# A change to a kernel

A Trainium2 kernel in Tile for eight cores. Each change is traced through the code before it is run; then its result is given, and at the end why.

## The inputs

From the reference program:

~~~python
D_MODEL = 1024
BATCH = 1
SEQ = 1024
DEPTH = 1
CTX_LEN = 256
GRID_W = 64
D_MIX = D_MODEL
D_CONV = D_MIX // 2
D_RWKV = D_MIX - D_CONV
RWKV_HEAD = 64
RWKV_HEADS = D_RWKV // RWKV_HEAD
W_LORA = 64
A_LORA = 64
G_LORA = 128
N_DIR = 2
D_FF = ((8 * D_MODEL // 3 + 127) // 128) * 128
PROJ = 3 * D_CONV + 3 * D_RWKV + W_LORA + A_LORA + G_LORA
RMS_EPS = 1e-6
GN_EPS = 64e-5
DECAY_SCALE = math.exp(-0.5)
kernel_name = "hybrid_conv_rwkv7_convffn_dit"
_drawn_inputs = setup_float32
def setup_float32(seed: int = 0) -> dict:
    key = jax.random.key(0)
    ks = jax.random.split(key, 32)
    L, D = DEPTH, D_MODEL
    def nrm(k, shape, s):
        return jax.random.normal(k, shape, jnp.float32) * s
    return {
        "x": nrm(ks[0], (BATCH, SEQ, D), 1.0),
        "c": nrm(ks[1], (BATCH, D), 1.0),
        "ctx": nrm(ks[2], (BATCH, CTX_LEN, D), 1.0),
        "c_ctx": nrm(ks[3], (D,), 1.0),
        "ada_w": nrm(ks[4], (L, D, 6 * D), 0.5 * D ** -0.5),
        "ada_b": nrm(ks[5], (L, 6 * D), 0.01),
        "norm1_g": 1.0 + nrm(ks[6], (L, D), 0.1),
        "norm2_g": 1.0 + nrm(ks[7], (L, D), 0.1),
        "w_in": nrm(ks[8], (L, D, PROJ), D ** -0.5),
        "conv_a_w": nrm(ks[9], (L, 3, D_CONV), 3 ** -0.5),
        "rw_w0": nrm(ks[10], (L, N_DIR, D_RWKV), 0.5),
        "rw_w_up": nrm(ks[11], (L, N_DIR, W_LORA, D_RWKV), 0.5 * W_LORA ** -0.5),
        "rw_a0": nrm(ks[12], (L, N_DIR, D_RWKV), 0.5),
        "rw_a_up": nrm(ks[13], (L, N_DIR, A_LORA, D_RWKV), 0.5 * A_LORA ** -0.5),
        "rw_k_k": 0.85 + nrm(ks[14], (L, D_RWKV), 0.05),
        "rw_k_a": 1.0 + nrm(ks[15], (L, D_RWKV), 0.05),
        "rw_r_k": nrm(ks[16], (L, RWKV_HEADS, RWKV_HEAD), 0.1),
        "rw_g_up": nrm(ks[17], (L, G_LORA, D_RWKV), G_LORA ** -0.5),
        "rw_ln_g": 1.0 + nrm(ks[18], (L, D_RWKV), 0.1),
        "rw_ln_b": nrm(ks[19], (L, D_RWKV), 0.01),
        "w_out": nrm(ks[20], (L, D_MIX, D), D_MIX ** -0.5),
        "ffn_w_up": nrm(ks[21], (L, D, 2 * D_FF), D ** -0.5),
        "ffn_conv_w": nrm(ks[22], (L, 3, 3, D_FF), 1.0 / 3.0),
        "ffn_conv_b": nrm(ks[23], (L, D_FF), 0.01),
        "ffn_w_down": nrm(ks[24], (L, D_FF, D), D_FF ** -0.5),
        "final_g": 1.0 + nrm(ks[25], (D,), 0.1),
    }
def setup_float32(seed=0):
    import zlib
    import numpy as np
    out = dict(_drawn_inputs(seed))
    spreads = {}
    factors = {'ctx': 8.0,
     'c_ctx': 8.0,
     'ada_b': 3.781,
     'rw_w0': 2.974,
     'rw_w_up': 7.774,
     'rw_k_k': 56.182,
     'rw_k_a': 8.0,
     'rw_ln_g': 5.422,
     'rw_ln_b': 58.955,
     'ffn_conv_b': 33.278}
    for name, (base, spread) in spreads.items():
        noise = np.random.default_rng([zlib.crc32(name.encode()), seed]).standard_normal(out[name].shape)
        drawn = base * np.exp(spread * noise) if base else spread * noise
        out[name] = __import__('jax').numpy.asarray(drawn.astype(out[name].dtype))
    for name, factor in factors.items():
        out[name] = (out[name] * factor).astype(out[name].dtype)
    return out
def setup_inputs():
    return {k: jnp.asarray(v).astype(jnp.bfloat16) for k, v in setup_float32(0).items()}
~~~

## The kernel

This version passes the check below. Parts that the changes do not touch are left out, as marked.

~~~python
import numpy as np
import ml_dtypes
import concourse.bass as bass
import concourse.tile as tile
from concourse.libnrt import PhysicalAddress, get_dma_mask_from_physical, logical_to_physical_core_id
from concourse import mybir
from concourse.kernels.custom_comms.mesh import tile_mesh_allgather_device, tile_mesh_alltoall_device
AX = ("core_a", "core_b", "hbm")
BF = mybir.dt.bfloat16
F32 = mybir.dt.float32
AF = mybir.ActivationFunctionType
OP = mybir.AluOpType
X = mybir.AxisListType.X
GROUPS = [list(range(8))]
C = float(np.exp(-0.5))
NT = 10
FF = 352
FT = [(0, 128), (128, 128), (256, 96)]
def input_shard_spec():
    s = (None, None, AX)
    return {
        "ada_w": s, "ada_b": (None, AX), "conv_a_w": s,
        "rw_w0": s, "rw_w_up": (None, None, None, AX), "rw_a0": s, "rw_a_up": (None, None, None, AX),
        "rw_k_k": (None, AX), "rw_k_a": (None, AX), "rw_r_k": (None, AX, None), "rw_g_up": s,
        "rw_ln_g": (None, AX), "rw_ln_b": (None, AX),
        "ffn_conv_w": (None, None, None, AX), "ffn_conv_b": (None, AX),
    }
# ... lines 28 to 32 left out
    def put(name, a):
        where[name] = (sum(p.shape[1] for p in parts), a.shape[1])
        parts.append(a.astype(np.float32))
# ... lines 36 to 52 left out
def kernel(tc, ins, outs):
    nc = tc.nc
    V, A, P, G, SP = nc.vector, nc.scalar, nc.tensor, nc.gpsimd, nc.sync
# ... lines 56 to 59 left out
    def act(o, i, func=AF.Identity, bias=0.0, scale=1.0, **kw):
        A.activation(out=o, in_=i, func=func, bias=bias, scale=scale, **kw)
    from contextlib import ExitStack
    es = ExitStack()
    pp = es.enter_context(tc.tile_pool(name="pp", bufs=1))
    ps = es.enter_context(tc.psum_pool(name="ps", bufs=5))
    pscan = es.enter_context(tc.psum_pool(name="pscan", bufs=1))
    pacc = es.enter_context(tc.psum_pool(name="pacc", bufs=2))
    cst = pp.tile([128, cst_np.shape[1]], BF, name="cst")
    def K(name):
        o, n = where[name]
        return cst[:, o:o + n]
    def psum(shape, dt=F32, name="ps"):
        return ps.tile(shape, dt, name=name, tag="ps")
    ET = mybir.EngineType
    esB = ExitStack()
    pB = esB.enter_context(tc.tile_pool(name="pB", bufs=1))
    esA = ExitStack()
    pA = esA.enter_context(tc.tile_pool(name="pA", bufs=1))
    esX = ExitStack()
    pX = esX.enter_context(tc.tile_pool(name="pX", bufs=1))
    mhalf = pp.tile([128, 16], F32, name="mhalf")
    def rsqrt(o, i, n):
        return G.tensor_tensor(out=o, in0=i, in1=mhalf[:, 0:n], op=OP.pow)
    front = tc.manual_schedule(engines={ET.Pool, ET.DVE, ET.Activation, ET.SP, ET.PE})
    front.__enter__()
    crow = pX.tile([32, 128], BF, name="crow")
    A.dma_start(out=crow[0:8, :], in_=ins["c"][0, :].rearrange("(k p) -> k p", p=128))
    A.dma_start(out=crow[8:16, :], in_=ins["c_ctx"][:].rearrange("(k p) -> k p", p=128))
    A.dma_start(out=cst[:, 0:256], in_=cst_dram[:, 0:256])
    A.dma_start(out=crow[16:24, :], in_=ins["norm1_g"][0, :].rearrange("(k p) -> k p", p=128))
    A.dma_start(out=crow[24:32, :], in_=ins["norm2_g"][0, :].rearrange("(k p) -> k p", p=128))
    aw = pX.tile([128, 8, 768], BF, name="aw")
# ... lines 93 to 95 left out
    ab = pX.tile([128, 768], BF, name="ab")
    V.memset(ab[:], 0.0)
    A.dma_start(out=ab[0:1, :], in_=ins["ada_b"][0:1, :])
    xr = []
    def load_x(t):
        xt = pX.tile([128, 1024], BF, name=f"xt{t}")
        src = ins["ctx"][0, t * 128:(t + 1) * 128, :] if t < 2 else ins["x"][0, (t - 2) * 128:(t - 1) * 128, :]
        xr.append(xt)
        return SP.dma_start(out=xt[:], in_=src)
# ... lines 105 to 107 left out
    wup = pp.tile([128, 128], BF, name="wup")
    aup = pp.tile([128, 128], BF, name="aup")
    w0row = pp.tile([128, 128], BF, name="w0row")
# ... lines 111 to 113 left out
    up = pB.tile([128, 1026], BF, name="up")
    G.memset(up[:, 0:1], 0.0)
    G.memset(up[:, 1025:1026], 0.0)
    AR = pB.tile([128, 2, 1280], BF, name="AR")
    pc = psum([128, 32], BF, name="pc")
    P.transpose(pc[:], crow[:], K("ident")[0:32, 0:32])
    sg0 = pX.tile([128, 16], F32, name="sg0")
    act(sg0[:], pc[:, 0:16], AF.Tanh, scale=0.5)
    ct = pp.tile([128, 32], BF, name="ct")
    V.tensor_copy(out=ct[:], in_=pc[:])
    n1, n2 = ct[:, 16:24], ct[:, 24:32]
    sc2 = pX.tile([128, 2, 8], BF, name="sc2")
    chalf = pX.tile([128, 16], F32, name="chalf")
    V.tensor_scalar(out=chalf[:], in0=pc[:, 0:16], scalar1=0.5, scalar2=None, op0=OP.mult)
    V.scalar_tensor_tensor(out=sc2[:].rearrange("p v k -> p (v k)"), in0=sg0[:], scalar=1.0, in1=chalf[:], op0=OP.add, op1=OP.mult)
# ... lines 129 to 134 left out
    mc = pp.tile([128, 12], F32, name="mc")
    mall = pp.tile([128, 8, 12], F32, name="mall")
    mcol = mall[:].rearrange("p r (j v) -> p (r j) v", v=2)
    s1 = pp.tile([128, 8, 2], F32, name="s1")
    s2 = pp.tile([128, 8], F32, name="s2")
    V.tensor_copy(out=mc[:], in_=pmc[:].rearrange("p j v -> p (j v)"))
    tile_mesh_allgather_device(tc, mall[:], mc[:], "R p f -> S p R f", replica_groups=GROUPS)
    sent = pp.tile([128, 1], F32, name="sent")
    sent_i = G.memset(sent[:], 0.0)
    gate_i = load_x(6)
    tc.add_manual_dep(gate_i.ins, sent_i.ins.name, mybir.DependencyInfo(mybir.DependencyClass.Sync, mybir.DependencyReason.DATA), reason="exchange first")
    for t in range(7, 10):
        load_x(t)
    win = pA.tile([128, 8, 640], BF, name="win")
    wsrc = ins["w_in"][0, :, :].rearrange("(k p) c -> p k c", p=128)
    def load_w(j, blk):
        SP.dma_start(out=win[:, :, j * 64:(j + 1) * 64], in_=wsrc[:, :, bass.ds(pid * 64 + blk * 512, 64)])
# ... lines 152 to 154 left out
    def dup(name, src):
        t = pp.tile([128, 1], BF, name=name)
        for h in (0, 1):
            SP.dma_start(out=t[h * 64:(h + 1) * 64, :], in_=src)
        return t
    a0 = pp.tile([128, 1], BF, name="a0")
# ... lines 161 to 172 left out
    gup = pp.tile([128, 64], BF, name="gup")
    SP.dma_start(out=gup[:], in_=ins["rw_g_up"][0, :, :])
    lng = pp.tile([128, 64], BF, name="lng")
    lnb = pp.tile([128, 64], BF, name="lnb")
    SP.dma_start(out=lng[:], in_=ins["rw_ln_g"][0:1, :].to_broadcast([128, 64]))
    SP.dma_start(out=lnb[:], in_=ins["rw_ln_b"][0:1, :].to_broadcast([128, 64]))
    cw = pp.tile([128, 3], BF, name="cw")
    SP.dma_start(out=cw[64:128, :], in_=ins["conv_a_w"][0, :, :].rearrange("k c -> c k"))
    fcw = pp.tile([128, 3, 9], BF, name="fcw")
    fcb = pp.tile([128, 3], BF, name="fcb")
# ... lines 183 to 185 left out
    wo = pp.tile([128, 8, 1024], BF, name="wo")
# ... lines 187 to 189 left out
    wf = pp.tile([128, 8, 704], BF, name="wf")
# ... lines 191 to 193 left out
    xo = pp.tile([128, 1024], BF, name="xo")
    SP.dma_start(out=xo[:], in_=ins["x"][0, bass.ds(pid * 128, 128), :])
    fg = pp.tile([128, 1024], BF, name="fg")
    SP.dma_start(out=fg[:], in_=ins["final_g"][:].unsqueeze(0).to_broadcast([128, 1024]))
    h_t = pA.tile([128, 8, 1280], BF, name="h_t")
    ta = pA.tile([128, 1280], BF, name="ta")
    kkr = pA.tile([128, 1280], BF, name="kkr")
    sq = pA.tile([128, 1280], BF, name="sq")
    k2 = pB.tile([128, 1280], BF, name="k2")
    vcx = pB.tile([128, 1280], BF, name="vcx")
    r2 = pB.tile([128, 1280], BF, name="r2")
    ss = pp.tile([128, 16], F32, name="ss")
    rs = pp.tile([128, 16], F32, name="rs")
    V.memset(ss[:], 1.0)
    CH = [(0, 256), (256, 512), (768, 512)]
    TG = [(0, 2), (2, 4), (6, 4)]
    fl = lambda t_: t_[:].rearrange("p a b -> p (a b)")
    lo, hi = slice(0, 64), slice(64, 128)
    def square(t):
        if t in (3, 6):
            junk = pX.tile([128, 1024], BF, name="junkv", tag="junkv")
            V.scalar_tensor_tensor(out=junk[:], in0=xr[t][:], scalar=1.0, in1=xr[t][:], op0=OP.mult, op1=OP.mult, accum_out=ss[:, t:t + 1])
        else:
            junk = pX.tile([128, 1024], BF, name="junk", tag="junk")
            act(junk[:], xr[t][:], AF.Square, accum_out=ss[:, t:t + 1])
    def roots(t0, n=2):
        V.tensor_scalar(out=rs[:, t0:t0 + n], in0=ss[:, t0:t0 + n], scalar1=1.0 / 1024, scalar2=1e-6, op0=OP.mult, op1=OP.add)
        rsqrt(rs[:, t0:t0 + n], rs[:, t0:t0 + n], n)
    xns = {}
    def scale(t0):
        for t in (t0, t0 + 1):
            xns[t] = pX.tile([128, 1024], BF, name="xn", tag="xn", bufs=4)
            V.tensor_scalar(out=xns[t][:], in0=xr[t][:], scalar1=rs[:, t:t + 1], scalar2=None, op0=OP.mult)
    def turn(t0, bnk, per, i0):
        for t in (t0, t0 + 1):
            i = i0 + t - t0
            for k in range(8):
                P.transpose(bnk[k // per][:, k % per, i * 128:(i + 1) * 128], xns[t][:, k * 128:(k + 1) * 128], K("ident"))
    def modulate(bnk, per, o, n, a, ks, on_act):
        for k in ks:
            hv, pv_ = h_t[:, k, o:o + n], bnk[k // per][:, k % per, :]
            if k in on_act:
                act(hv, pv_, AF.Identity, scale=s1[:, k, a:a + 1], bias=mcol[:, k, a:a + 1])
            else:
                V.tensor_scalar(out=hv, in0=pv_, scalar1=s1[:, k, a:a + 1], scalar2=mcol[:, k, a:a + 1], op0=OP.mult, op1=OP.add)
    def bank(pool, tag, per, n):
        return pool.tile([128, per, n], BF, name="pt", tag=tag)
    def proj(col, ch, pool=None, ks=range(8), p=None):
        o, n = ch
        if p is None:
            p = pool.tile([128, n], F32, name="pj", tag="pS") if pool else psum([128, n], name="pj")
        for k in ks:
            P.matmul(p[:], lhsT=win[:, k, col * 128:(col + 1) * 128], rhs=h_t[:, k, o:o + n], start=k == 0, stop=k == 7)
        return p
    def proj_wa(ch):
        cs = slice(ch[0], ch[0] + ch[1])
        p = proj(3, ch)
        act(ta[lo, cs], p[lo, :], AF.Tanh)
        V.tensor_copy(out=ta[hi, cs], in_=p[hi, :])
    def proj_rk(ch):
        cs = slice(ch[0], ch[0] + ch[1])
        p = proj(0, ch)
        A.copy(out=k2[hi, cs], in_=p[hi, :])
        V.tensor_copy(out=k2[lo, cs], in_=p[hi, :])
        if ch[0]:
            A.copy(out=r2[lo, cs], in_=p[lo, :])
        def rest(late=False):
            V.tensor_scalar(out=kkr[:, cs], in0=k2[:, cs], scalar1=kk_w[:], scalar2=None, op0=OP.mult)
            V.tensor_tensor(out=sq[:, cs], in0=kkr[:, cs], in1=kkr[:, cs], op=OP.mult)
            r2_ = lambda: V.tensor_copy(out=r2[hi, cs], in_=p[lo, :])
            if ch[0]:
                r2_()
        return rest
    def proj_v(ch):
        p = proj(1, ch)
        A.copy(out=vcx[:, ch[0]:ch[0] + ch[1]], in_=p[:])
    for t in (0, 1, 2, 4, 5, 7, 8, 9):
        square(t)
# ... lines 272 to 278 left out
        V.scalar_tensor_tensor(out=s1[:, :, a], in0=mcol[:, 8:16, a], scalar=1.0, in1=n1, op0=OP.add, op1=OP.mult)
    scale(2)
    b1 = [bank(ps, "ps", 2, 512) for _ in range(3)] + [bank(pscan, "pS", 2, 512)]
    turn(2, b1, 2, 0)
    modulate(b0, 4, 0, 256, 1, range(3), ())
# ... lines 284 to 288 left out
    roots(6)
    proj_wa(CH[0])
    scale(6)
    b2 = [bank(pacc, "acc", 4, 256) for _ in range(2)]
    modulate(b1, 2, 256, 512, 0, range(8), (4, 5, 6, 7))
    roots(8)
    keys0 = proj_rk(CH[0])
    turn(6, b2, 4, 0)
    scale(8)
    proj_v(CH[0])
    modulate(b2, 4, 768, 256, 0, range(8), (4, 5, 6, 7))
    proj_wa(CH[1])
    keys1 = proj_rk(CH[1])
    b3 = [bank(ps, "ps", 4, 256) for _ in range(2)]
    turn(8, b3, 4, 0)
    modulate(b3, 4, 1024, 256, 0, range(8), (5, 6, 7))
    keys0()
    keys1()
    proj_v(CH[1])
    V.scalar_tensor_tensor(out=s2[:], in0=mcol[:, 32:40, 0], scalar=1.0, in1=n2, op0=OP.add, op1=OP.mult)
    bm = pB.tile([128, NT, 2, 2, 64], BF, name="bm")
    vm = pB.tile([128, NT, 2, 64], BF, name="vm")
    T = pB.tile([128, 2, NT, 128], BF, name="T")
    rkp = pB.tile([128, 1024], BF, name="rkp")
# ... lines 313 to 317 left out
        G.tensor_copy(out=T[:, d], in_=K("ident").unsqueeze(1).to_broadcast([128, NT, 128]))
    gdr = nc.dram_tensor("gate_rows", [2, 1024], F32)
    gb = []
    for i in (0, 1):
        SP.dma_start(out=gdr[i, :].rearrange("(k p) -> p k", p=128), in_=mcol[:, 16 + 24 * i:24 + 24 * i, 0])
        g = pp.tile([128, 1024], F32, name=f"gb{i}")
        SP.dma_start(out=g[:], in_=gdr[i:i + 1, :].to_broadcast([128, 1024]))
        gb.append(g)
    esX.close()
    esE = ExitStack()
    pE = esE.enter_context(tc.tile_pool(name="pE", bufs=1, reuse_waits="tile"))
    fd = pp.tile([128, 1, 9, 128], BF, name="fd")
    gp = pp.tile([128, 3, 18, 66], BF, name="gp")
    ac = [pp.tile([128, 8, 128], BF, name=f"ac{j}") for j in range(3)]
    fcw32 = pp.tile([128, 3, 9], F32, name="fcw32")
    cb = pB.tile([128, 1024], BF, name="cb")
    gs = pB.tile([128, 1024], BF, name="gs")
    be = pB.tile([128, 1280], BF, name="be")
    ka = pB.tile([128, 1280], BF, name="ka")
    vt = pB.tile([128, NT, 64], BF, name="vt")
    dst = pB.tile([128, 20], F32, name="dst")
    aT = pE.tile([128, 1280], BF, name="aT")
    sgt = pE.tile([128, NT, 128], BF, name="sgt")
    kkn = pE.tile([128, 1280], BF, name="kkn")
    kss = pE.tile([128, NT], F32, name="kss")
    krs = pE.tile([128, NT], F32, name="krs")
    dg = pE.tile([128, NT, 128], BF, name="dg")
    ei = pE.tile([128, NT, 128], BF, name="ei")
    ee = pE.tile([128, NT, 128], BF, name="ee")
    ev = pE.tile([128, NT, 128], BF, name="ev")
    t1 = pE.tile([128, 1280], BF, name="t1")
    t2 = pE.tile([128, 1280], BF, name="t2")
    omk = pE.tile([128, 1], F32, name="omk")
    kaf = pE.tile([128, 1], F32, name="kaf")
    def decay_in(i):
# ... lines 353 to 358 left out
        halve(i, sgt[:, t0:t0 + tn, :], p[:])
        o, n = CH[i]
        p = psum([128, n], name="pa")
        P.matmul(p[:], lhsT=aup[:], rhs=ta[:, o:o + n], start=True, stop=True)
        act(p[:], p[:], AF.Tanh, bias=a0h[:], scale=0.5)
        if i == 1:
            return lambda: halve(i, aT[:, o:o + n], p[:])
        halve(i, aT[:, o:o + n], p[:])
    def halve(i, o, t_):
        if i != 1:
            act(o, t_, AF.Identity, scale=0.5, bias=half[:])
        else:
            V.tensor_scalar(out=o, in0=t_, scalar1=0.5, scalar2=0.5, op0=OP.mult, op1=OP.add)
    def decay_out(t0):
        p = psum([128, 2, 256], name="pcum")
        for i in (0, 1):
            for d in (0, 1):
                P.matmul(p[d * 64:(d + 1) * 64, i, :], lhsT=sgt[:, t0 + i, d * 64:(d + 1) * 64],
                         rhs=K("tri")[:, d * 256:(d + 1) * 256], start=True, stop=True)
        act(ee[:, t0:t0 + 2, :], p[:, :, 128:256], AF.Exp, scale=-C)
        act(ev[:, t0:t0 + 2, :], p[:, :, 0:128], AF.Exp, scale=C)
        act(ei[:, t0:t0 + 2, :], p[:, :, 0:128], AF.Exp, scale=-C)
    def norms_in(t0, tn):
        r = slice(t0, t0 + tn)
        pss = psum([128, tn], name="pss")
        for t in range(t0, t0 + tn):
            P.matmul(pss[:, t - t0:t - t0 + 1], lhsT=sq[:, t * 128:(t + 1) * 128], rhs=K("half")[:, 0:1], start=True, stop=True)
        V.tensor_scalar(out=kss[:, r], in0=pss[:], scalar1=1e-24, scalar2=None, op0=OP.max)
        rsqrt(krs[:, r], kss[:, r], tn)
    def norms_dg(t0, tn):
        for t in range(t0, t0 + tn):
            V.tensor_scalar(out=dg[:, t, :], in0=K("ident"), scalar1=krs[:, t:t + 1], scalar2=None, op0=OP.mult)
    def norms_out(t0, tn, late=False):
        p = psum([128, tn, 128], name="pkn")
        P.matmul(p[:], lhsT=K("ones"), rhs=dg[:, t0:t0 + tn, :], start=True, stop=True)
        cs = slice(t0 * 128, (t0 + tn) * 128)
        f = lambda: V.tensor_tensor(out=kkn[:, cs], in0=kkr[:, cs], in1=p[:].rearrange("p a b -> p (a b)"), op=OP.mult)
        if late:
            return f
        f()
    def proj_conv(ch, p, ks=range(4, 8)):
        o, n = ch
        proj(2, ch, None, ks, p)
        A.copy(out=cb[hi, o - 256:o - 256 + n], in_=p[lo, :])
        return lambda: V.tensor_tensor(out=up[hi, o - 255:o - 255 + n], in0=p[hi, :], in1=vcx[hi, o:o + n], op=OP.mult)
    def alpha_beta(a, b):
        cs = slice(a, b)
        V.tensor_tensor(out=AR[:, 0, cs], in0=kkn[:, cs], in1=fl(ee)[:, cs], op=OP.mult)
        V.tensor_tensor(out=be[:, cs], in0=t2[:, cs], in1=fl(ev)[:, cs], op=OP.mult)
    def rho(a, b):
        V.tensor_tensor(out=AR[:, 1, a:b], in0=r2[:, a:b], in1=fl(ei)[:, a:b], op=OP.mult)
    def values():
        pv = psum([128, NT, 64], BF, name="pv")
        for t in range(NT):
            P.transpose(pv[:, t, :], vcx[lo, t * 128:(t + 1) * 128], K("ident")[0:64, 0:64])
        A.copy(out=vt[:], in_=pv[:])
    a0h = pE.tile([128, 1], F32, name="a0h")
    half = pp.tile([128, 1], F32, name="half")
    V.tensor_scalar(out=a0h[:], in0=a0[:], scalar1=0.5, scalar2=None, op0=OP.mult)
    G.memset(half[:], 0.5)
    V.tensor_scalar(out=omk[:], in0=ka_w[:], scalar1=-1.0, scalar2=1.0, op0=OP.mult, op1=OP.add)
    V.tensor_copy(out=kaf[:], in_=ka_w[:])
# ... lines 421 to 424 left out
    decay_out(0)
    proj_wa(CH[2])
    late_a()
    decay_out(2)
# ... lines 429 to 431 left out
    V.tensor_tensor(out=t2[:, 0:768], in0=kkn[:, 0:768], in1=aT[:, 0:768], op=OP.mult)
    alpha_beta(0, 768)
    keys2 = proj_rk(CH[2])
    G.tensor_scalar(out=t1[:, 0:768], in0=aT[:, 0:768], scalar1=kaf[:], scalar2=omk[:], op0=OP.mult, op1=OP.add)
    G.tensor_tensor(out=t1[:, 0:768], in0=t1[:, 0:768], in1=k2[:, 0:768], op=OP.mult)
    decay_in(2)
    def warm(n):
        p = psum([128, 512], name="pw")
        for _ in range(n):
            P.matmul(p[:], lhsT=K("zero"), rhs=cst[:, 0:512], start=True, stop=True)
    def bwd(ap, t0):
        hi_ = 3 if t0 < 2 else 23 - 2 * t0
        return ap[:, hi_:(hi_ - 4 if hi_ > 3 else None):-1]
    eic = ei[:].rearrange("p a (c i) -> p (a c) i", i=64)
    def proj_g(ch, ks, p=None):
        o, n = ch
        p = proj(4, ch, None, ks, p)
        if ks[-1] == 7:
            act(p[:], p[:], AF.Tanh, scale=0.5)
            act(gs[:, o - 256:o - 256 + n], p[:], AF.Identity, scale=0.5, bias=half[:])
        return p
    esD = ExitStack()
    pD = esD.enter_context(tc.tile_pool(name="pD", bufs=1, reuse_waits="tile", side="right"))
    def acc(shape, dt=F32, name="acc"):
        return pacc.tile(shape, dt, name=name, tag="acc")
    ORD = [4, 5, 6, 7, 3, 8, 2, 9]
    pos = {t: i for i, t in enumerate(ORD)}
    bc = lambda a, n=8: a.unsqueeze(2).to_broadcast([128, n, 64])
    bl = lambda a: a.unsqueeze(1).to_broadcast([128, 8, 64])
    TT = pD.tile([128, 2, NT, 128], BF, name="TT")
    pmx = pD.tile([128, NT, 2, 4, 128], BF, name="pmx")
    rhsA = pB.tile([128, 2, NT, 128], BF, name="rhsA")
    kt = pB.tile([128, 2, NT, 128], BF, name="kt")
# ... lines 465 to 472 left out
        def mask():
            o = pmx[:, t0:t0 + n, j].rearrange("p t (q d) c -> p t q d c", d=2)[:, :, q0:q1, d, :]
            m = K(f"mask{j}").rearrange("p (q d c) -> p q d c", q=2, d=2)[:, q0:q1, d, :]
            V.tensor_tensor(out=o, in0=p[:], in1=m.unsqueeze(1).to_broadcast([128, n, nq, 128]), op=OP.mult)
        return mask
    def unit_diag(t0, tn, d=slice(0, 2)):
        o = pmx[:, t0:t0 + tn, 0, d, :]
        V.tensor_tensor(out=o, in0=o, in1=K("ident").unsqueeze(1).unsqueeze(1).to_broadcast([128, tn, d.stop - d.start, 128]), op=OP.add)
    def first_t(t0, tn, d=slice(0, 2)):
        V.tensor_tensor(out=TT[:, d, t0:t0 + tn, :].rearrange("p d t c -> p t d c"), in0=pmx[:, t0:t0 + tn, 0, d, :],
                        in1=K("pair").unsqueeze(1).unsqueeze(1).to_broadcast([128, tn, d.stop - d.start, 128]), op=OP.mult)
    def alpha_tokens(t0):
        p = psum([128, 2, 128], BF, name="ptA")
        for i in (0, 1):
            P.transpose(p[:, i, :], AR[:, 0, (t0 + i) * 128:(t0 + i + 1) * 128], K("ident"))
        A.copy(out=rhsA[:, :, t0:t0 + 2, 0:64], in_=p[:].rearrange("p t (d c) -> p d t c", d=2))
    def akv(t0):
        p = psum([128, 2, 2, 64], name="pLV")
        for i in (0, 1):
            for d in (0, 1):
                P.matmul(p[:, d, i, :], lhsT=pmx[:, t0 + i, 1, d, :], rhs=vt[:, t0 + i, :], start=True, stop=True)
        A.copy(out=rhsA[:, :, t0:t0 + 2, 64:128], in_=p[:])
    def key_tokens(t0):
        p = psum([128, 2, 2, 128], BF, name="ptK")
        for i in (0, 1):
            P.transpose(p[:, 0, i, :], ka[:, (t0 + i) * 128:(t0 + i + 1) * 128], K("ident"))
            P.transpose(p[:, 1, i, :], be[:, (t0 + i) * 128:(t0 + i + 1) * 128], K("ident"))
        A.copy(out=kt[:, :, t0:t0 + 2, :], in_=p[:])
        for c, r in enumerate((lo, hi)):
            G.tensor_copy(out=bm[r, t0:t0 + 2, c], in_=kt[r, 1, t0:t0 + 2].rearrange("p t (d c) -> p t d c", d=2))
    WN = {4: 0, 6: 0}
    UNITS = [(0, 0, 6), (1, 0, 6), (0, 6, 4), (1, 6, 4)]
    class Level:
        def __init__(self, n):
            self.n, self.W, self.y = n, {}, {}
        def half(self, ap, h):
            return ap.rearrange("p (b h n) -> p b h n", h=2, n=self.n)[:, :, h, :]
        def halfg(self, ap, h):
            return ap.rearrange("p g (b h n) -> p g b h n", h=2, n=self.n)[:, :, :, h, :]
        def comp(self, ap):
            return ap.rearrange("p g (b n) -> p g b n", n=self.n)
        def one(self, ap):
            return ap.rearrange("p (b n) -> p b n", n=self.n)
        def prepare(self, u):
            d, p0, tn = UNITS[u]
            k = 2 * (WN[tn] % 4)
            WN[tn] += 1
            if tn == 6:
                w = gp[:].rearrange("p a b c -> p (a b c)")[:, k * 384:k * 384 + 768]
            else:
                w = ac[k // 4][:].rearrange("p a b -> p (a b)")[:, k % 4 * 256:k % 4 * 256 + 512]
            w = w.rearrange("p (t c) -> p t c", t=tn)
            G.tensor_copy(out=self.halfg(w, 1 - d), in_=self.half(K("ident"), 1 - d).unsqueeze(1).to_broadcast([128, tn, 64 // self.n, self.n]))
            self.W[u] = w
        def correct(self, u):
            d, p0, tn = UNITS[u]
            n = self.n
            pY = psum([128, tn, 64], name="pY")
            for i in range(tn):
                P.matmul(self.one(pY[:, i, :]), lhsT=pmx[:, p0 + i, 0, d, :], rhs=self.half(T[:, d, p0 + i, :], d), start=True, stop=True)
            m = self.one(K(f"lev{n}_{d}")).unsqueeze(1).to_broadcast([128, tn, 64 // n, n])
            V.tensor_tensor(out=self.halfg(self.W[u], d), in0=self.comp(pY[:]), in1=m, op=OP.mult)
        def apply(self, u):
            d, p0, tn = UNITS[u]
            W = self.W[u]
            if self.n < 32:
                pT = psum([128, tn, 64], name="pT")
                for i in range(tn):
                    P.matmul(self.one(pT[:, i, :]), lhsT=TT[:, d, p0 + i, :], rhs=self.half(W[:, i, :], d), start=True, stop=True)
                A.copy(out=self.halfg(T[:, d, p0:p0 + tn], d), in_=self.comp(pT[:]))
            pq = psum([128, tn, 64], name="pTT")
            for i in range(tn):
                P.matmul(self.one(pq[:, i, :]), lhsT=W[:, i, :], rhs=self.half(TT[:, d, p0 + i, :], 1 - d), start=True, stop=True)
            o = self.halfg(TT[:, d, p0:p0 + tn], 1 - d)
            if u == 7:
                V.tensor_copy(out=o, in_=self.comp(pq[:]))
            else:
                A.copy(out=o, in_=self.comp(pq[:]))
    rkh = pD.tile([128, 1], BF, name="rkh")
    cd = fd[:, 0, 0:3, 0:64]
    def bonus_gate():
        pgt = psum([128, 8, 64], name="pgate")
        pb = pscan.tile([128, 8], F32, name="pbon", tag="pS")
        for t in range(2, NT):
            ts_ = slice((t - 2) * 128, (t - 1) * 128)
            P.matmul(pb[:, pos[t]:pos[t] + 1], lhsT=rkp[:, ts_], rhs=rkh[:], start=True, stop=True)
            P.matmul(pgt[:, pos[t], :], lhsT=gs[:, ts_], rhs=gup[:], start=True, stop=True)
        A.copy(out=bon[:], in_=pb[:])
        A.copy(out=gt[:], in_=pgt[:])
    def bonus_gate_late():
        G.tensor_tensor(out=lg[:], in0=gt[:], in1=bl(lng[:]), op=OP.mult)
        for q, ts_ in ((slice(0, 4), slice(4, 8)), (slice(4, 6), slice(3, 9, 5)), (slice(6, 8), slice(2, 10, 7))):
            G.tensor_tensor(out=bg[:, q, :], in0=vt[:, ts_, :], in1=bc(bon[:, q], q.stop - q.start), op=OP.mult)
        G.tensor_tensor(out=bg[:], in0=bg[:], in1=bl(lnb[:]), op=OP.add)
        G.tensor_tensor(out=bg[:], in0=bg[:], in1=gt[:], op=OP.mult)
    def conv(h):
        p = acc([128, 512], name="pcv")
        for k in range(3):
            P.matmul(p[64:128, :], lhsT=cd[64:128, k, :], rhs=up[64:128, h * 512 + k:h * 512 + k + 512], start=k == 0, stop=k == 2)
        return lambda: V.tensor_tensor(out=Y[64:128, h * 4:(h + 1) * 4, :].rearrange("p a b -> p (a b)"), in0=p[64:128, :], in1=cb[64:128, h * 512:(h + 1) * 512], op=OP.mult)
    def first(u):
        d, p0, tn = UNITS[u]
        l1 = Level(1)
        p = psum([128, tn, 64], name="pT")
        for i in range(tn):
            P.matmul(l1.one(p[:, i, :]), lhsT=TT[:, d, p0 + i, :], rhs=l1.half(K("ident"), d), start=True, stop=True)
        A.copy(out=l1.halfg(T[:, d, p0:p0 + tn], d), in_=l1.comp(p[:]))
    levels = [Level(n) for n in (2, 4, 8, 16, 32)]
    STEPS = [(0, 0), (0, 1), (1, 0), (1, 1)]
# ... lines 582 to 584 left out
    def step(what, g):
        li, u = STEPS[g]
        getattr(levels[li], what)(u)
    m0 = [products(0, 0, 0, 4, 0, 1, psum), products(0, 0, 4, 2, 0, 1, acc), products(0, 1, 0, 4, 0, 1, psum), products(0, 1, 4, 2, 0, 1, acc)]
    keys2()
    cv1 = proj(2, CH[1], pscan, range(4))
    m0[0]()
    norms_in(6, 4)
    for u in range(2):
        levels[0].prepare(u)
    proj_v(CH[2])
    m0[1]()
    unit_diag(0, 6, slice(0, 1))
# ... lines 598 to 609 left out
    G.tensor_scalar(out=t1[:, 768:], in0=aT[:, 768:], scalar1=kaf[:], scalar2=omk[:], op0=OP.mult, op1=OP.add)
    V.tensor_tensor(out=t2[:, 768:], in0=kkn[:, 768:], in1=aT[:, 768:], op=OP.mult)
    alpha_beta(768, 1280)
    first(1)
    conv_up = [proj_conv(CH[1], cv1)]
    levels[0].correct(0)
    levels[0].correct(1)
    m1 = [products(0, d, 6, 4, 0, 1, acc) for d in (0, 1)]
    g1 = proj_g(CH[1], range(4))
    step("prepare", 2)
    step("prepare", 3)
# ... lines 621 to 628 left out
    values()
    proj_g(CH[1], range(4, 8), g1)
    for g in (4, 5):
        step("prepare", g)
    G.tensor_tensor(out=t1[:, 768:], in0=t1[:, 768:], in1=k2[:, 768:], op=OP.mult)
    G.tensor_tensor(out=ka[:, 0:768], in0=t1[:, 0:768], in1=fl(ev)[:, 0:768], op=OP.mult)
    G.tensor_tensor(out=ka[:, 768:], in0=t1[:, 768:], in1=fl(ev)[:, 768:], op=OP.mult)
    G.tensor_copy(out=dst[lo, :], in_=eic[lo, :, 63])
    G.tensor_copy(out=dst[hi, 3::-1], in_=eic[hi, 0:4, 0])
    G.tensor_copy(out=dst[hi, 19:3:-1], in_=eic[hi, 4:20, 0])
    rho(256, 1280)
    conv_up[0]()
    cv2 = proj(2, CH[2], pscan, range(2))
    first(2)
    first(3)
    G.tensor_copy(out=vm[lo, :, 0, :], in_=vt[lo])
    G.tensor_copy(out=vm[hi, :, 1, :], in_=vt[hi])
    for k in range(3):
        G.tensor_scalar(out=cd[64:128, k, :], in0=K("ident")[64:128, 64:128], scalar1=cw[64:128, k:k + 1], scalar2=None, op0=OP.mult)
    esE.close()
    def solve(t0):
        p = psum([128, 2, 2, 2, 64], name="pG")
        for i in (0, 1):
            for d in (0, 1):
                P.matmul(p[:, i, :, d, :], lhsT=TT[:, d, t0 + i, :], rhs=rhsA[:, d, t0 + i, :], start=True, stop=True)
        o, i_ = ng[:, t0:t0 + 2, :], p[:].rearrange("p i a d c -> p i (a d c)")
        if t0 == 2:
            V.tensor_scalar(out=o, in0=i_, scalar1=-1.0, scalar2=None, op0=OP.mult)
        else:
            act(o, i_, AF.Identity, scale=-1.0)
    def map_m(t0):
        p = psum([128, 4, 2, 64], name="pM")
        P.matmul(p[:].rearrange("p a b c -> p a (b c)"), lhsT=K("ident"), rhs=K("ident").unsqueeze(1).to_broadcast([128, 4, 128]), start=True, stop=False)
        for i in (0, 1):
            P.matmul(p[:, 2 * i:2 * i + 2].rearrange("p a b c -> p (a b c)"), lhsT=ng[:, t0 + i, 0:128], rhs=bm[:, t0 + i].rearrange("p a b c -> p (a b c)"), start=False, stop=i == 1)
        def fwd():
            A.copy(out=ms[0:64, 2 * t0:2 * t0 + 4, 0:64], in_=p[0:64, :, 0, :])
        def rev():
            A.copy(out=bwd(ms[64:128], t0)[:, :, 64:128], in_=p[64:128, :, 1, :])
        return fwd, rev
    def map_u(t0):
        p = psum([128, 2, 4, 64], name="pU")
        for i in (0, 1):
            P.matmul(p[:, :, 2 * i:2 * i + 2, :], lhsT=kt[:, 0, t0 + i, :], rhs=vm[:, t0 + i].unsqueeze(1).to_broadcast([128, 2, 2, 64]), start=i == 0, stop=False)
        for i in (0, 1):
            for ci in (0, 1):
                P.matmul(p[:, :, 2 * i + ci, :], lhsT=bm[:, t0 + i, ci].rearrange("p a b -> p (a b)"), rhs=ng[:, t0 + i, 128:256].rearrange("p (d v) -> p d v", d=2), start=False, stop=i == 1 and ci == 1)
        def fwd():
            V.tensor_tensor(out=us[0:64, 2 * t0:2 * t0 + 4, :], in0=p[0:64, 0], in1=dst[0:64, 2 * t0:2 * t0 + 4].unsqueeze(2).to_broadcast([64, 4, 64]), op=OP.mult)
        def rev():
            V.tensor_tensor(out=bwd(us[64:128], t0), in0=p[64:128, 1], in1=bwd(dst[64:128], t0).unsqueeze(2).to_broadcast([64, 4, 64]), op=OP.mult)
        return fwd, rev
    def chunk_maps(t0):
        for f in map_m(t0) + map_u(t0):
            f()
    fill = [[] for _ in range(20)]
    def one(shape, name):
        return pscan.tile(shape, F32, name=name, tag="pS")
    def pair(j, t0, n):
        q = (1, 2) if j == 0 else (0, 1 if t0 == 0 else 2)
        ms_ = [products(j, d, t0, n, *q, acc) for d in (0, 1)]
        late.extend(ms_)
    late = []
    for i in range(5):
        t0 = 2 * i
        fill[2 * i] += [lambda t0=t0: pair(1, t0, 2)]
        fill[1 + i] += [lambda t0=t0: alpha_tokens(t0)]
        fill[(6, 7, 9, 11, 12)[i]] += [lambda t0=t0: key_tokens(t0)]
        fill[2 * i + 2] += [lambda t0=t0: akv(t0)]
    for k, t0 in enumerate((2, 6)):
        fill[11 + 2 * k] += [lambda t0=t0: pair(0, t0, 4)]
    for h in (0, 1):
        fill[14 + h] += [lambda h=h: late.append(conv(h))]
    g2 = []
    fill[2] += [lambda: proj(2, CH[2], None, range(2, 5), cv2)]
    fill[3] += [lambda: conv_up.append(proj_conv(CH[2], cv2, range(5, 8)))]
    fill[4] += [lambda: conv_up[1](), lambda: g2.append(proj_g(CH[2], range(2)))]
    for i in (5, 6, 7):
        fill[i] += [lambda i=i: proj_g(CH[2], range(2 * i - 8, 2 * i - 6), g2[0])]
    fill[10] += [lambda: V.tensor_tensor(out=rkp[:], in0=r2[:, 256:], in1=k2[:, 256:], op=OP.mult)]
    fill[16] += [bonus_gate]
    fill[17] += [lambda: solve(0), lambda: solve(2)]
    fill[18] += [lambda: solve(4), lambda: chunk_maps(0), bonus_gate_late]
    for g in range(20):
        if g + 4 < 20 and g > 1:
            step("prepare", g + 4)
        if g > 1:
            step("apply", g)
        if 1 < g < 16:
            step("correct", g + 2)
        for f in fill[g]:
            f()
        if g in (16, 17):
            step("correct", g + 2)
        if late:
            late.pop(0)()
        if g == 7:
            esA.close()
            pF = esD.enter_context(tc.tile_pool(name="pF", bufs=1, reuse_waits="tile"))
            ms = pF.tile([128, 20, 128], BF, name="ms")
            rz = pF.tile([128, 8, 2, 2, 128], BF, name="rz")
            bon = pF.tile([128, 8], F32, name="bon")
            gt = pF.tile([128, 8, 64], F32, name="gt")
            lg = pF.tile([128, 8, 64], BF, name="lg")
            bg = pF.tile([128, 8, 64], F32, name="bg")
            Y = pF.tile([128, 8, 128], BF, name="Y")
            ng = pF.tile([128, NT, 256], BF, name="ng")
            us = pF.tile([128, 20, 64], F32, name="us")
            S = pF.tile([128, 20, 64], BF, name="S")
            yg = pF.tile([128, 8, 64], BF, name="yg")
            gst = pF.tile([128, 8, 2], F32, name="gst")
            bst = pF.tile([128, 8, 6], F32, name="bst")
            grs = pF.tile([128, 8], F32, name="grs")
            gnm = pF.tile([128, 8], F32, name="gnm")
            yc = [pF.tile([128, n, 64], F32, name=f"yc{b}") for b, n in enumerate((4, 2, 2))]
# ... lines 744 to 750 left out
    G.tensor_copy(out=fcw32[0:96], in_=fcw[0:96])
    G.tensor_copy(out=fcw32[96:128, 0:2], in_=fcw[96:128, 0:2])
    assert not late
    PAIRS = (0, 2, 8, 4, 6)
    def out_maps(t0):
        p = psum([128, 2, 2, 128], name="pR")
        P.matmul(p[:], lhsT=K("ident"), rhs=AR[:, 1, t0 * 128:(t0 + 2) * 128].rearrange("p (i c) -> p i c", i=2).unsqueeze(2).to_broadcast([128, 2, 2, 128]), start=True, stop=False)
        for i in (0, 1):
            P.matmul(p[:, i], lhsT=ng[:, t0 + i, 0:128], rhs=pmx[:, t0 + i, 0, 2:4, :], start=False, stop=i == 1)
        for d, r in enumerate((lo, hi)):
            for i in (0, 1):
                o_ = rz[r, t0 + i - 2, d].rearrange("p c x -> p (c x)")
                o_ = bass.AP(tensor=o_.tensor, offset=o_.offset, ap=[list(o_.ap[0]), [192, 2], [1, 64]])
                A.copy(out=o_, in_=p[r, i, d, :].rearrange("p (c x) -> p c x", c=2))
    def ytile(t):
        b = 0 if pos[t] < 4 else pos[t] // 2 - 1
        return py[b][:, pos[t] - (0, 4, 6)[b], :]
    def y_local(t):
        o = ytile(t)
        for d in (0, 1):
            P.matmul(o, lhsT=pmx[:, t, 1, 2 + d, :], rhs=vt[:, t, :], start=False, stop=False)
            P.matmul(o, lhsT=pmx[:, t, 0, 2 + d, :], rhs=ng[:, t, 128 + d * 64:192 + d * 64], start=False, stop=False)
    def y_state(t, stop):
        o = ytile(t)
        for ci in (0, 1):
            P.matmul(o, lhsT=rz[:, t - 2, 0, ci, :], rhs=S[:, 2 * t + ci, :], start=False, stop=False)
        for ci in (0, 1):
            P.matmul(o, lhsT=rz[:, t - 2, 1, ci, :], rhs=S[:, 23 - 2 * t - ci, :], start=False, stop=stop and ci == 1)
    def scan(st):
        p = pscan.tile([128, 64], F32, name="pS", tag="pS")
        P.matmul(p[:], lhsT=ms[:, st, :], rhs=S[:, st, :], start=True, stop=True)
        V.scalar_tensor_tensor(out=S[:, st + 1, :], in0=p[:], scalar=dst[:, st:st + 1], in1=us[:, st, :], op0=OP.mult, op1=OP.add)
    GROUPS_T = [(0, 4), (4, 2), (6, 2)]
    SL = [slice(2, 6), slice(1, 7, 5), slice(0, 8, 7)]
    def moments(*qs):
        for q in qs:
            b = 0 if q < 4 else q // 2 - 1
            V.bn_stats(out=bst[:, q, :], in_=py[b][:, q - GROUPS_T[b][0], :])
    def gather(*qs):
        for q in qs:
            V.bn_aggr(out=gst[:, q, :], in_=bst[:, q, :])
    def inverse_std(q0, n=4):
        V.tensor_scalar(out=grs[:, q0:q0 + n], in0=gst[:, q0:q0 + n, 1], scalar1=64e-5, scalar2=None, op0=OP.add)
        rsqrt(grs[:, q0:q0 + n], grs[:, q0:q0 + n], n)
    def normalize():
        V.scalar_tensor_tensor(out=gnm[:, 0:4], in0=gst[:, 0:4, 0], scalar=-1.0, in1=grs[:, 0:4], op0=OP.mult, op1=OP.mult)
        for i in range(4):
            act(yc[0][:, i, :], py[0][:, i, :], AF.Identity, scale=grs[:, i:i + 1], bias=gnm[:, i:i + 1])
            if i % 2:
                G.tensor_tensor(out=yc[0][:, i - 1:i + 1], in0=yc[0][:, i - 1:i + 1], in1=lg[:, i - 1:i + 1], op=OP.mult)
    def center(b):
        for i in (0, 1):
            q = 2 + 2 * b + i
            V.scalar_tensor_tensor(out=yc[b][:, i, :], in0=py[b][:, i, :], scalar=gst[:, q, 0:1], in1=lg[:, q], op0=OP.subtract, op1=OP.mult)
    def scale(b):
        for i in (0, 1):
            q = 2 + 2 * b + i
            V.scalar_tensor_tensor(out=yg[:, q, :], in0=yc[b][:, i, :], scalar=grs[:, q:q + 1], in1=bg[:, q, :], op0=OP.mult, op1=OP.add)
    def place(q0, sl, n=2, eng=None):
        pyt = psum([64, n, 128], BF, name="pyt")
        for i in range(n):
            P.transpose(pyt[:, i, :], yg[:, q0 + i, :], K("ident"))
        if eng is V:
            V.tensor_copy(out=Y[0:64, sl, :], in_=pyt[:])
        else:
            A.copy(out=Y[0:64, sl, :], in_=pyt[:])
    G.memset(ac[2][96:128], 0.0)
    for k in range(9):
        G.tensor_scalar(out=fd[0:96, 0, k, :], in0=K("ident")[0:96, :], scalar1=fcw[0:96, 2, k:k + 1], scalar2=None, op0=OP.mult)
    for f in map_m(2):
        f()
    scan(0)
    solve(8)
    u2 = map_u(2)
    u2[0]()
    scan(1)
    for f in map_m(8)[::-1]:
# ... lines 828 to 849 left out
    py = [pacc.tile([128, 4, 64], F32, name="py", tag="acc"), pacc.tile([128, 2, 64], F32, name="py", tag="acc"), psum([128, 2, 64], name="py2")]
# ... lines 851 to 901 left out
    V.tensor_tensor(out=yg[:, 0:4], in0=yc[0][:], in1=bg[:, 0:4], op=OP.add)
# ... lines 903 to 905 left out
    YR = pp.tile([128, 8, 128], BF, name="YR")
# ... lines 907 to 909 left out
    x1 = pp.tile([128, 1024], F32, name="x1")
    x1b = pp.tile([128, 1024], BF, name="x1b")
    x1s = pp.tile([128, 8], F32, name="x1s")
    jk = pp.tile([128, 256], BF, name="jk")
    PIECES = [(0, 256), (256, 256), (512, 256), (768, 128), (896, 128)]
    def piece_bank(q, n, name):
        pool, tag = ((pacc, "acc"), (pacc, "acc"), (pscan, "pS"), (ps, "ps"), (ps, "ps"))[q]
        return pool.tile([128, n], F32, name=name, tag=tag)
    rt = pp.tile([128, 512], F32, name="rt")
    def residual(col, q, p, g, src, dst_):
        o_ = 256 * (q % 2)
        t_ = rt[:, o_:o_ + dst_.shape[1]]
        V.tensor_tensor(out=t_, in0=p, in1=g, op=OP.mult)
        V.tensor_tensor(out=dst_, in0=t_, in1=src, op=OP.add)
        if q < 3:
            act(jk[:, 0:dst_.shape[1]], dst_, AF.Square, accum_out=x1s[:, q:q + 1])
    def inverse_rms(col):
        r_, last = rs[:, col:col + 1], x1[:, 768:]
        V.tensor_reduce(out=ss[:, col:col + 1], in_=x1s[:, 0:3], axis=X, op=OP.add)
        V.scalar_tensor_tensor(out=rt[:, 256:512], in0=last, scalar=1.0, in1=last, op0=OP.mult, op1=OP.mult, accum_out=x1s[:, 4:5])
        V.tensor_scalar(out=ss[:, col:col + 1], in0=ss[:, col:col + 1], scalar1=1.0 / 1024, scalar2=1e-6, op0=OP.mult, op1=OP.add)
        V.scalar_tensor_tensor(out=r_, in0=x1s[:, 4:5], scalar=1.0 / 1024, in1=ss[:, col:col + 1], op0=OP.mult, op1=OP.add)
        rsqrt(r_, r_, 1)
    for q, (o, n) in enumerate(PIECES):
# ... lines 934 to 937 left out
        if q < 3:
            G.tensor_copy(out=x1b[:, o:o + n], in_=x1[:, o:o + n])
        else:
            A.copy(out=x1b[:, o:o + n], in_=x1[:, o:o + n])
    warm(4)
    esD.close()
    esB.close()
    pC = es.enter_context(tc.tile_pool(name="pC", bufs=1, reuse_waits="tile"))
    wd = pC.tile([128, 8, 3, 1024], BF, name="wd")
    inverse_rms(12)
    xd = pC.tile([128, 128], BF, name="xd2")
    V.tensor_scalar(out=xd[:], in0=K("ident"), scalar1=rs[:, 12:13], scalar2=None, op0=OP.mult)
    h2 = pC.tile([128, 8, 128], BF, name="h2")
    H2 = [pC.tile([128, 8, 2, 128], BF, name=f"H2{i}") for i in range(4)]
# ... lines 952 to 966 left out
    def up_part(p, n, c0, h, ks):
        for k in ks:
            m_i = P.matmul(p[0:n].rearrange("p a b -> p (a b)"), lhsT=wf[:, k, c0:c0 + n], rhs=H2[k // 2][:, 4 * h:4 * h + 4, k % 2, :], start=k == 0, stop=k == 7)
        return m_i
    def bank8(i):
        pool, tag = ((ps, "ps"), (pacc, "acc"), (pscan, "pS"))[i]
        return pool.tile([128, 8, 64], F32, name="pup", tag=tag)
    def gate_out(j, h, p):
        o, n = FT[j]
        return A.copy(out=gp[0:n, j, 1 + 8 * h:9 + 8 * h, 1:65], in_=p[0:n])
    def taps_dve(j, late={}):
        o, n = FT[j]
        ts_ = [pC.tile([128, 8, 64], F32, name="tap", tag="tap", bufs=4) for _ in (0, 1)]
        for i in range(11):
            for h, t in enumerate(ts_):
# ... lines 982 to 986 left out
                if k == 0:
                    V.tensor_scalar(out=t[0:n], in0=src, scalar1=fcw32[0:n, j, 0:1], scalar2=None, op0=OP.mult)
                else:
                    V.scalar_tensor_tensor(out=t[0:n], in0=src, scalar=fcw32[0:n, j, k:k + 1], in1=t[0:n], op0=OP.mult, op1=OP.add)
            for f in late.get(i, ()):
                f()
        return ts_
    def taps_pe(j, h, ks):
        o, n = FT[j]
        p = bank8(0)
        for k in range(ks):
            dy, dx = divmod(k, 3)
            P.matmul(p[0:n], lhsT=fd[0:n, 0, k, 0:n], rhs=gp[0:n, j, dy + 8 * h:dy + 8 * h + 8, dx:dx + 64], start=k == 0, stop=k == ks - 1)
        return p
    def swish(j, h, t):
        o, n = FT[j]
        si = pC.tile([128, 512], BF, name="si", tag="si", bufs=6)
        act(si[0:n], t[0:n].rearrange("p a b -> p (a b)"), AF.Silu, bias=fcb[0:n, j:j + 1])
        return si
    def times(eng, j, h):
        o, n = FT[j]
        eng.tensor_tensor(out=ac[j][0:n, 4 * h:4 * h + 4, :], in0=si[j, h][0:n].rearrange("p (a b) -> p a b", a=4), in1=vs[j, h][0:n], op=OP.mult)
    def send(j):
        n_ = cc.remote_dma_broadcast_einops(acr[j][:], ac[j][:], remote_sem=cc.sems[j], rearrange="R P S F -> S P R F")
        cc.wait_inc(cc.sems[j], n_, acquire=[acr[j][:]])
    acr = [pC.tile([128, 8, 128], BF, name=f"acr{j}") for j in range(3)]
    og = pC.tile([128, 2, 8, 512], BF, name="og")
    for c in (0, 1):
        G.memset(og[:, c, 1:, :], 0.0)
    ALL = range(8)
    pg, pv, vs, si, tp = {}, {}, {}, {}, {}
    def val_out(j, h):
        o, n = FT[j]
        v = pC.tile([128, 4, 128], BF, name="vs", tag="vs", bufs=6)
        A.copy(out=v[0:n].rearrange("p a b -> p (a b)"), in_=pv[j, h][0:n].rearrange("p a b -> p (a b)"))
        vs[j, h] = v
    def gate(j, h, ks):
        o, n = FT[j]
        if (j, h) not in pg:
            pg[j, h] = bank8(0)
        m_i = up_part(pg[j, h], n, o, h, ks)
        if ks[-1] == 7:
            gate_out(j, h, pg[j, h])
        return m_i
    def value(j, h, b):
        o, n = FT[j]
        pv[j, h] = bank8(b)
        up_part(pv[j, h], n, FF + o, h, ALL)
        val_out(j, h)
    def taps_act(j, h, ks, t=None):
        o, n = FT[j]
        if t is None:
            t = pC.tile([128, 8, 64], F32, name="tacc")
        for k in ks:
            dy, dx = divmod(k, 3)
            src = gp[0:n, j, dy + 8 * h:dy + 8 * h + 8, dx:dx + 64]
            q = t if k == 0 else pC.tile([128, 8, 64], F32, name="tprod", tag="tprod", bufs=4)
            act(q[0:n], src, AF.Identity, scale=fcw32[0:n, j, k:k + 1])
            if k:
                G.tensor_tensor(out=t[0:n], in0=t[0:n], in1=q[0:n], op=OP.add)
        return t
# ... lines 1048 to 1050 left out
    HI = range(4, 8)
    m_i = gate(0, 0, HI)
    for jj in (0, 2, 1):
        o, n = FT[jj]
        w_i = SP.dma_start(out=wd[0:n, :, jj, :], in_=ins["ffn_w_down"][0, :, :].rearrange("(r q) c -> q r c", q=FF)[o:o + n])
        tc.add_manual_dep(w_i.ins, m_i.ins.name, mybir.DependencyInfo(mybir.DependencyClass.Sync, mybir.DependencyReason.DATA), reason="behind the exchange")
# ... lines 1057 to 1066 left out
    t21 = pC.tile([128, 8, 64], F32, name="tac1")
# ... lines 1068 to 1081 left out
    si[2, 1] = swish(2, 1, tp[2, 1])
    tp[1, 0], tp[1, 1] = taps_dve(1, {3: (lambda: times(V, 0, 0), lambda: times(V, 0, 1)), 6: (lambda: times(V, 2, 0), lambda: times(V, 2, 1))})
    with tc.collective(replica_groups=GROUPS, shared_outs=[a_[:] for a_ in acr], sems=3, stream="a") as cc:
        send(0)
# ... lines 1086 to 1094 left out
    for q, (o, n) in enumerate(PIECES):
        pd.append(piece_bank(q, n, "pd"))
    xf = pC.tile([128, 1024], F32, name="xf")
    for i, j in enumerate((0, 2, 1)):
# ... lines 1099 to 1107 left out
    V.tensor_tensor(out=xf[:, 768:], in0=x1[:, 768:], in1=fg[:, 768:], op=OP.mult)
# ... lines 1109 to 1112 left out
        V.tensor_scalar(out=og[:, c, 0, 192:512], in0=xf[:, o + 192:o + 512], scalar1=r_, scalar2=None, op0=OP.mult)
    SP.dma_start(out=out[0, 0:128, :].rearrange("p (a c) -> p a c", a=2), in_=og[:, :, 0, :])
    parts = [og[:, c, a:b, :] for c in (0, 1) for a, b in ((1, 4), (4, 8))]
    with tc.collective(replica_groups=GROUPS, shared_outs=parts, sems=4, stream="o") as cc:
        for arm in tc.SwitchCoreId([mybir.EngineType.Pool], n=256):
            rank = arm.logical % 8
            if rank:
# ... lines 1120 to 1122 left out
                for c in (0, 1):
                    cc.remote_dma(og[:, c, rank, :], og[:, c, 0, :], remote_sem=cc.sems[2 * c + rank // 4], pid=pa.pnc, routing_id=pa.rid, dma_engine_mask=mask)
            else:
                cc.wait_entry_barrier(synchronizes=parts)
                for i, part in enumerate(parts):
# ... lines 1128 to 1139 left out
~~~

## The check

Each version is built for the chip and then run in the instruction-level simulator with its race detector on. The run must end, and the outputs must be finite and agree with the reference within bounds. A version can fail by a data race, a semaphore race, a deadlock, NaN or inf, wrong values, a read of memory that it has not written, or a refusal by the build. The simulator fills memory that was never written with NaN and refuses most reads of bytes that still belong to an earlier tile. Tile gives a tile its slot at its first write; tiles of one tag take their slots in the order in which the code first writes them, while other ready work may be reordered; a deadlock over slots is found when the kernel is built.

## Change 1, to the kernel above

~~~diff
--- before.py
+++ after.py
@@ -569,7 +569,7 @@
         p = acc([128, 512], name="pcv")
         for k in range(3):
             P.matmul(p[64:128, :], lhsT=cd[64:128, k, :], rhs=up[64:128, h * 512 + k:h * 512 + k + 512], start=k == 0, stop=k == 2)
-        return lambda: V.tensor_tensor(out=Y[64:128, h * 4:(h + 1) * 4, :].rearrange("p a b -> p (a b)"), in0=p[64:128, :], in1=cb[64:128, h * 512:(h + 1) * 512], op=OP.mult)
+        A.copy(out=Y[64:128, h * 4:(h + 1) * 4, :].rearrange("p a b -> p (a b)"), in_=p[64:128, :])
     def first(u):
         d, p0, tn = UNITS[u]
         l1 = Level(1)
@@ -636,16 +636,12 @@
     G.tensor_copy(out=dst[lo, :], in_=eic[lo, :, 63])
     G.tensor_copy(out=dst[hi, 3::-1], in_=eic[hi, 0:4, 0])
     G.tensor_copy(out=dst[hi, 19:3:-1], in_=eic[hi, 4:20, 0])
-    rho(256, 1280)
-    conv_up[0]()
-    cv2 = proj(2, CH[2], pscan, range(2))
     first(2)
     first(3)
     G.tensor_copy(out=vm[lo, :, 0, :], in_=vt[lo])
     G.tensor_copy(out=vm[hi, :, 1, :], in_=vt[hi])
     for k in range(3):
         G.tensor_scalar(out=cd[64:128, k, :], in0=K("ident")[64:128, 64:128], scalar1=cw[64:128, k:k + 1], scalar2=None, op0=OP.mult)
-    esE.close()
     def solve(t0):
         p = psum([128, 2, 2, 2, 64], name="pG")
         for i in (0, 1):
@@ -698,14 +694,30 @@
     for k, t0 in enumerate((2, 6)):
         fill[11 + 2 * k] += [lambda t0=t0: pair(0, t0, 4)]
     for h in (0, 1):
-        fill[14 + h] += [lambda h=h: late.append(conv(h))]
+        fill[14 + h] += [lambda h=h: conv(h)]
     g2 = []
-    fill[2] += [lambda: proj(2, CH[2], None, range(2, 5), cv2)]
-    fill[3] += [lambda: conv_up.append(proj_conv(CH[2], cv2, range(5, 8)))]
-    fill[4] += [lambda: conv_up[1](), lambda: g2.append(proj_g(CH[2], range(2)))]
-    for i in (5, 6, 7):
-        fill[i] += [lambda i=i: proj_g(CH[2], range(2 * i - 8, 2 * i - 6), g2[0])]
-    fill[10] += [lambda: V.tensor_tensor(out=rkp[:], in0=r2[:, 256:], in1=k2[:, 256:], op=OP.mult)]
+    def cv2(i):
+        if i == 0:
+            g2.append(proj(2, CH[2], pscan, range(3)))
+        elif i == 1:
+            proj(2, CH[2], None, range(3, 6), g2[0])
+        else:
+            conv_up.append(proj_conv(CH[2], g2.pop(), range(6, 8)))
+    def cg2(i):
+        if i == 0:
+            g2.append(proj(4, CH[2], pscan, range(2)))
+        else:
+            proj_g(CH[2], range(2 * i, 2 * i + 2), g2[0])
+        if i == 3:
+            g2.pop()
+    fill[2] += [conv_up[0]]
+    fill[4] += [lambda: rho(256, 1280)]
+    for i in range(3):
+        fill[3 + i] += [lambda i=i: cv2(i)]
+    fill[6] += [lambda: conv_up[1]()]
+    for i in range(4):
+        fill[6 + i] += [lambda i=i: cg2(i)]
+    fill[4] += [lambda: G.tensor_tensor(out=rkp[:], in0=r2[:, 256:], in1=k2[:, 256:], op=OP.mult)]
     fill[16] += [bonus_gate]
     fill[17] += [lambda: solve(0), lambda: solve(2)]
     fill[18] += [lambda: solve(4), lambda: chunk_maps(0), bonus_gate_late]
@@ -722,7 +734,8 @@
             step("correct", g + 2)
         if late:
             late.pop(0)()
-        if g == 7:
+        if g == 9:
+            esE.close()
             esA.close()
             pF = esD.enter_context(tc.tile_pool(name="pF", bufs=1, reuse_waits="tile"))
             ms = pF.tile([128, 20, 128], BF, name="ms")
@@ -815,6 +828,9 @@
         else:
             A.copy(out=Y[0:64, sl, :], in_=pyt[:])
     G.memset(ac[2][96:128], 0.0)
+    for h in (0, 1):
+        o_ = Y[64:128, h * 4:(h + 1) * 4, :].rearrange("p a b -> p (a b)")
+        G.tensor_tensor(out=o_, in0=o_, in1=cb[64:128, h * 512:(h + 1) * 512], op=OP.mult)
     for k in range(9):
         G.tensor_scalar(out=fd[0:96, 0, k, :], in0=K("ident")[0:96, :], scalar1=fcw[0:96, 2, k:k + 1], scalar2=None, op0=OP.mult)
     for f in map_m(2):
~~~

### Trace

1. The diff, hunk by hunk.
 - `conv(h)`: the returned DVE multiply by `cb` becomes an immediate `A.copy` of `p[64:128]` (tag "acc") into `Y[64:128]`.
 - Before `solve`: `rho(256, 1280)`, `conv_up[0]()`, `cv2 = proj(...)` and `esE.close()` leave.
 - Fill table: `conv(h)` no longer enters `late`; new functions `cv2(i)` and `cg2(i)` use `g2` and tag "pS". `conv_up[0]` goes to `fill[2]`, `rho` to `fill[4]`, `cv2` to 3..5, `conv_up[1]` to 6, `cg2` to 6..9, and `rkp` moves from DVE at `fill[10]` to Pool at `fill[4]`.
 - Loop: pools close and pF opens at g == 9, with `esE.close()` first.
 - After `G.memset(ac[2]...)`: two Pool multiplies of `Y[64:128]` by `cb`, in place.

2. `conv`. Is `Y` defined when the copy is traced? pF opens at the end of trip 9; `conv(0)` runs in trip 14 and `conv(1)` in trip 15. The operand is fp32 PSUM read by ScalarE into bf16 SBUF, which the Trainium skill's PSUM page allows.

3. Do the "acc" slots (bufs=2) still turn over? Trip 13 runs `pair(0, 6, 4)`: two tiles. One mask is popped in trip 13, the other in trip 14, after `fill[14]`. `conv(0)` takes the first tile's slot, whose mask came in trip 13; its own copy is issued at once. `conv(1)` in trip 15 takes the second's slot, whose mask came in trip 14. No cycle arises.

4. Does `late` drain for `assert not late`? Pairs add 2 in trips 0, 2, 4, 6, 8, and 2 in trips 11 and 13; each trip pops one. Trips 0 to 9 use up ten, trips 11 to 14 use four. The list is empty after trip 14.

5. Removed block, first line: `rho(256, 1280)`. It is
 `V.tensor_tensor(out=AR[:, 1, a:b], in0=r2[:, a:b], in1=fl(ei)[:, a:b], op=OP.mult)`.
 It is the only printed writer of `AR[:, 1, ...]`; `alpha_beta` writes only `AR[:, 0, cs]`. The question is whether anything reads `AR[:, 1]` before `fill[4]` reaches it.
 The fill lines give `fill[2 * i] += [lambda t0=t0: pair(1, t0, 2)]` with `t0 = 2 * i`. In `pair`, `q = (1, 2) if j == 0 else (0, 1 if t0 == 0 else 2)`.
 - i = 0: trip 0, t0 = 0, q = (0, 1): first half only.
 - i = 1: trip 2, t0 = 2, q = (0, 2): both halves, tiles 2 and 3.
 - i = 2: trip 4, t0 = 4, q = (0, 2).
 - i = 3 and 4: trips 6 and 8.

6. What is half 1? The start of `products` is left out, so its matmul is not printed. The printed part shows `pmx` indexed by (q d) with `[:, :, q0:q1, d, :]`. `akv` uses `pmx[:, t, 1, d, :]` (q = 0) for the alpha rows, while `y_local` uses `pmx[:, t, 1, 2 + d, :]` (q = 1) for the output rows, and `out_maps` pairs `AR[:, 1, ...]` with `pmx[:, t, 0, 2:4]`. `AR` itself is `[128, 2, 1280]` with 0 alpha and 1 rho. The special case that drops q = 1 for t0 = 0 matches `rho` starting at column 256: tiles 0 and 1 have no rho. So q = 1 takes `AR[:, 1]` as an operand.

7. Order by hand. Trip 2 runs `pair(1, 2, 2)`, needing `AR[:, 1, 256:512]`. `rho` is appended to `fill[4]` after the loop that put `pair(1, 4, 2)` there, so trip 4 runs `pair(1, 4, 2)`, needing `AR[:, 1, 512:768]`, and then `rho`. Dependencies follow the order of the code, so the later write becomes a write-after-read of those matmuls, not their source. Two pairs therefore read half 1 of tiles 2 to 5 unwritten. Before the change `rho` stood ahead of the whole loop. `AR` has a slot already through `alpha_beta`, so the tile exists and only half 1 is unfilled. Finding: columns 256 to 767 of `AR[:, 1]` are read before any write.

8. Does it matter downstream? `mask()` multiplies by the mask, and NaN times 0 stays NaN, and `y_local` feeds those `pmx` rows into `py`. The matmul that takes them comes far earlier, in trip 2.

9. Remaining places: "pS" (bufs=1). `cv1` is read by `A.copy` and then `conv_up[0]` in trip 2. `cv2(0)` in trip 3 opens the next tile with k = 0..2, trip 4 adds 3..5, trip 5 adds 6, 7 with the stop, and `g2.pop()` empties the list. Trip 6 runs `conv_up[1]()`, then `cg2(0)` opens tile 3 with k = 0, 1; trips 7, 8, 9 add 2..3, 4..5, 6..7. Every k appears once and the reader precedes the next tile.

10. Pools: `win` and `h_t` in pA are last read by `cg2(3)` in trip 9, before `esA.close()` in that trip. `ei` in pE is read by `rho` in trip 4, before `esE.close()`. LIFO order (pE above pA) holds.

11. `rkp` on Pool reads `r2` and `k2`, both SBUF, written by `keys2()` and its neighbours before the loop; `bonus_gate` reads it in trip 16. The Pool multiply on `Y` uses SBUF operands only, and `cb` comes from `A.copy` in trip 5 at latest.

12. Weighing: slots, pools and the drain of `late` all close. The early read of `AR[:, 1]` is certain on every schedule, since code order fixes the dependency. It is met at the PE in trip 2, before any output. Since the bytes were never written they hold the NaN fill, but a report worded as NaN would be the alternative form of the same fault only if the read itself were not refused. The forecast is a failure by reading unwritten memory.

Verdict before the run: it reads memory that it has not written, or goes out of bounds (chance of passing: 4 in 100).

### Result

The version read memory that it had not written, or went out of bounds.

~~~text
concourse.bass_interp.WorkerFailure: Worker process crashed during simulation: 1 (exit code 1), 2 (exit code 1), 3 (exit code 1), 4 (exit code 1), 5 (exit code 1), 6 (exit code 1), 7 (exit code 1), 8 (exit code 1)
Worker 1 raised RuntimeError: Attempt to read data for sbuf tensor AR_156 (id: 21) accessed memory that's partially uninitialized
(The other workers' errors are in this exception's `raised`, and on stderr.)
~~~

## Trying a fix

Steps 5 to 7 found it: the message's tensor AR_156 is `AR`, whose half 1 `pair(1, 2, 2)` reads in trip 2, before `rho` in `fill[4]`. The repair needs `rho` ahead of that pair; `fill[1]` supplies this and keeps it in the loop.

~~~diff
--- before.py
+++ after.py
@@ -712,5 +712,5 @@
             g2.pop()
     fill[2] += [conv_up[0]]
-    fill[4] += [lambda: rho(256, 1280)]
+    fill[1] += [lambda: rho(256, 1280)]
     for i in range(3):
         fill[3 + i] += [lambda i=i: cv2(i)]
~~~

Trip 1 now writes columns 256 to 1279 of `AR[:, 1]`, before the pairs of trips 2, 4, 6 and 8. Its inputs `r2` and `ei` were ready before the loop in the passing version, and the later close of pE keeps `ei` alive. No tile or slot is added. The remaining risk is a fault hidden behind the crash, in the moved pS groups, the pool closes at trip 9 or the left-out lines there; the printed order shows none. Chance of passing: 86 in 100.

The patched version passed the check.

The run confirms that with `rho` in `fill[1]` the patched version passes the whole check; it was not run on a chip. The patch cures the fault at its source. It gives up the later place of `rho` in trip 4, also for columns 768 to 1279, which the pairs of trips 6 and 8 need first. The end of the trip 0 list would serve too. That `pair(1, 2, 2)` is the reader rests on left-out lines of `products`.

## Why change 1 failed

The deciding rule comes from the check: a version can fail by a read of memory that it has not written, here a matmul's read of `AR[:, 1]`. A later write in code order cannot serve an earlier read, so it only has to wait for that read. Before the change, `rho` stood ahead of the whole loop and so protected every pair.

On a chip the values would be wrong (not run): by the code, the matmuls take stale bytes, and a later `rho` cannot reach the products already formed, which `y_local` multiplies into `py`.

The trace in hindsight. The forecast was right. Steps 5 and 7 decided it: `q` covers both halves from t0 = 2 on, and `rho` comes after `pair(1, 4, 2)` in trip 4. The recount holds: two pairs, and fourteen masks added and popped by trip 14. Step 6 rested on `products`, partly left out, and inferred that half 1 is an operand; the failing run and the passing patch support this. The alternative raised in step 12, a report worded as NaN, did not occur: the read itself was refused. The patched version keeps the pS order, the pool closing at g == 9 and the Pool multiplies on `Y`, so those were not where the failure lay.

To carry over. When a producer moves from ahead of a loop into a fill slot, list every reader by trip with its column range, and check that each slice is written earlier in code order: ahead of the loop, in an earlier trip, or earlier in the same trip.
